# A change to a kernel

A Trainium2 kernel in raw Bass. Each change is traced through the code before it is run; then its result is given, and at the end why.

## The inputs

From the reference program:

~~~python
D_MODEL = 1024
BATCH = 1
SEQ = 512
DEPTH = 2
N_MIXERS = 2
N_NSA_LAYERS = (DEPTH + 1) // 2
N_HGRN_LAYERS = DEPTH // 2
NSA_HEADS = 16
NSA_KV_GROUPS = 4
NSA_GROUP_SIZE = NSA_HEADS // NSA_KV_GROUPS
NSA_HEAD_DIM = D_MODEL // NSA_HEADS
NSA_Q_DIM = NSA_HEADS * NSA_HEAD_DIM
NSA_KV_DIM = NSA_KV_GROUPS * NSA_HEAD_DIM
NSA_IN_DIM = NSA_Q_DIM + 6 * NSA_KV_DIM + 3 * NSA_HEADS
CMP_BLOCK = 32
CMP_STRIDE = 16
SEL_BLOCK = 64
N_SELECT = 8
WINDOW = 512
Q_BLOCK = 32
FORCED_SCORE = 1.0e4
REL_BUCKETS = 32
REL_MAX_DISTANCE = 1024
HGRN_EXPAND = 128
HGRN_HEADS = D_MODEL // HGRN_EXPAND
HGRN_KEY_DIM = HGRN_EXPAND
HGRN_VALUE_DIM = D_MODEL // HGRN_HEADS
HGRN_F_DIM = HGRN_HEADS * HGRN_KEY_DIM
HGRN_IN_DIM = 2 * HGRN_F_DIM + 2 * D_MODEL
HGRN_CHUNK = 32
MOE_GROUPS = 4
MOE_EXPERTS_PER_GROUP = 4
MOE_EXPERTS = MOE_GROUPS * MOE_EXPERTS_PER_GROUP
MOE_TOP_K = 2
MOE_FF = 512
MOE_ROW_BLOCK = 128
NORM_EPS = 1e-6
HEAD_DIM = 64
D_FF = 2752
A_HEADS = 6
A_WIDTH = 384
def setup_inputs(seed=0):
    out = dict(first_inputs(seed))
    for name, value in second_inputs(seed + 1).items():
        if name != "x":
            out[name + "_2"] = value
    return out
def setup_inputs(seed=0):
    import zlib
    import numpy as np
    out = dict(_drawn_inputs(seed))
    spreads = {}
    factors = {'norm_g': 3.33,
     'nsa_q_gain': 8.0,
     'nsa_k_gain': 8.0,
     'nsa_cmp_pe': 6.578,
     'hgrn_lower_bounds': 7.655,
     'hgrn_out_gain': 6.9,
     'ffn1_norm_2': 3.292,
     'rwkv_a0_2': 2.866,
     'rwkv_k_k_2': 8.0,
     'rwkv_k_a_2': 4.81,
     'rwkv_ln_w_2': 5.805,
     'rwkv_ln_b_2': 8.0,
     'rwkv_vres_mu_2': 44.427,
     'rwkv_v0_2': 67.989,
     'dsa_kv_norm_2': 8.0,
     'ffn2_norm_2': 4.671,
     'final_norm_2': 22.117}
    for name, (base, spread) in spreads.items():
        noise = np.random.default_rng([zlib.crc32(name.encode()), seed]).standard_normal(out[name].shape)
        drawn = base * np.exp(spread * noise) if base else spread * noise
        out[name] = jnp.asarray(drawn.astype(out[name].dtype))
    for name, factor in factors.items():
        out[name] = (out[name] * factor).astype(out[name].dtype)
    return out
~~~

## The kernel

This version passes the check below. Parts that the changes do not touch are left out, as marked.

~~~python
from contextlib import ExitStack
from itertools import chain
import numpy as np
import concourse.bass as bass
from concourse import mybir
ALU = mybir.AluOpType
ACT = mybir.ActivationFunctionType
F32 = mybir.dt.float32
F32R = mybir.dt.float32r
I32 = mybir.dt.int32
AX = mybir.AxisListType.X
NEG = -1.0e30
# ... lines 13 to 15 left out
SLOT = 4096
ARENA = 26240
# ... lines 18 to 23 stand in the diff
         ("vmu", 1), ("w0", 6), ("a0", 6), ("lora", 768), ("kk", 6), ("ka", 6), ("rk", 6), ("lnw", 6),
# ... lines 25 to 49 left out
    def mark(self, *key):
        self.n += self.step
        if key:
            self.table[key] = self.n
        return self.sem, self.step
    def also(self, *key):
        self.table[key] = self.n
    def at(self, *key):
        return self.sem, self.table[key] if self.final else 0
# ... lines 59 to 61 left out
    def wait_ge(self, sem, value):
        if value > self.known.get(id(sem), 0):
            self.known[id(sem)] = value
            self.e.wait_ge(sem, value)
    def chain(self):
        self.wait_ge(self.sem, self.n)
class Count:
    def op(self, *args, **kw):
        return self
    then_inc = wait_ge = dma_start = indirect_dma_start = matmul = transpose = activation = op
# ... lines 72 to 81 left out
    def take(self, key, *ends):
        i = self.n % len(self.bufs)
        self.n += 1
        self.place[key], self.before_it[key], self.ends[i] = i, self.ends[i], ends
        return self.bufs[i]
    def buf(self, key):
        return self.bufs[self.place.get(key, 0)]
    def before(self, key):
        return [signal.at(*event) for signal, *event in self.before_it[key]]
# ... lines 91 to 93 left out
def by_halves(x):
    return x.rearrange("p (a b) -> p b a", a=2)
# ... lines 96 to 110 left out
def build(nc, T, out):
    ctx = ExitStack()
    with ctx:
# ... lines 114 to 117 left out
        def both(name, n):
            with nc.sbuf_tensor(name, [128, n], F32) as a:
                pass
            return a, sb(name + "_r", [128, n], F32R)
        slot_bufs = [sb(f"slot{i}", [128, SLOT])[:, :] for i in range(NSLOT)]
        xT = sb("xT", [128, 8, 512])
        hflat, hflat_r = both("hT", 4096)
# ... lines 125 to 134 left out
        arena, arena_r = both("arena", ARENA)
        psum = [ctx.enter_context(nc.psum_tensor(f"ps{i}", [128, 512], F32)) for i in range(8)]
# ... lines 137 to 143 stand in the diff
        consts_in, x_in, inputs_in = (Signal(sem(n), 16) for n in ("consts_in", "x_in", "inputs_in"))
# ... lines 145 to 149 left out
        rows_out = [Signal(sem(f"rows_out{i}"), 16) for i in range(2)]
        combined = [Signal(sem(f"combined{i}"), 16) for i in range(8)]
# ... lines 152 to 167 left out
            def take(self, key, *ends):
                return all_banks.take((self.stage, key), *ends)
            def buf(self, key):
                return all_banks.buf((self.stage, key))
            def before(self, key):
                return all_banks.before((self.stage, key))
# ... lines 174 to 183 left out
            def r(self, *shape):
                self.at += -self.at % 64
                return self.f(*shape, of=arena_r)
            def f(self, *shape, of=arena):
                n = int(np.prod(shape))
                assert self.at + n <= self.end, (self.at, n, self.end)
                ap = of[:, self.at:self.at + n]
                self.at += n
                if len(shape) == 2:
                    ap = ap.rearrange("p (a b) -> p a b", a=shape[0])
                if len(shape) == 3:
                    ap = ap.rearrange("p (a b c) -> p a b c", a=shape[0], b=shape[1])
                return ap
# ... lines 197 to 199 left out
        def cn(name):
            o, w = COFF[name]
            return const[:, o:o + w]
        ident, ones, blk = cn("ident"), cn("ones"), cn("blk")
# ... lines 204 to 225 left out
        def fetch(s, key, src, cols, *ends):
            buf, arrived = slots.take(key, *ends)
            for end in slots.before(key):
                sp.wait_ge(*end)
            s.dma_start(buf[:, 0:cols], src).then_inc(*arrived.mark(*key))
        def fetch_job(s, c, j):
            n = c.last_piece(j)
            fetch(s, (c.name, "job", j), c.jobs[j][0], c.jobs[j][1], (act, c.name, "hi", n), (dve, c.name, "lo", n))
        def fetch_jobs(s, c):
            for j in range(len(c.jobs)):
                fetch_job(s, c, j)
# ... lines 237 to 252 left out
        def cut_lo(v, c, i):
            c, i = cut_at(c, i)
            if c is None:
                return
            j, off, w = c.pieces[i]
            src, _ = slots.buf((c.name, "job", j))
            hi, lo = pairs.buf((c.name, i))
            dve.wait_ge(*act.at(c.name, "hi", i))
            v.tensor_tensor(lo[:, 0:w], src[:, off:off + w], hi[:, 0:w].bitcast(F32), ALU.subtract) \
                .then_inc(*dve.mark(c.name, "lo", i))
        def lin3_pe(p, c, ps, pieces, name, count, rh, rl, end, kt=8, ready=None, first=0, stacked=False):
# ... lines 264 to 305 left out
        def tok3_pe(p, c, ps, pieces, name, width, rh, rl, end, ready=None):
# ... lines 307 to 324 left out
        def busy_pe(p, bank, count):
            for _ in range(count):
                p.matmul(bank, ident, const[:, 0:bank.shape[-1]], start=True, stop=True, skip_group_check=True)
# ... lines 328 to 339 left out
        def rms_act(a, name, ps, m, dst, bias=None, split=False):
# ... lines 341 to 355 left out
        def rms_dve(v, name, m, dst, gain, bias=None, lo=None):
# ... lines 357 to 476 left out
        early, late = adas[0:4], adas[4:]
# ... lines 478 to 533 left out
        ar = Arena()
        Rb = ar.f(16, 512)
        pre.slices = [(arena[:, 4096 + i * SLOT:4096 + (i + 1) * SLOT], weights_in[NSLOT + i]) for i in range(4)]
        ar = Arena(20480)
# ... lines 538 to 541 left out
        pre.ps = Banks("pre")
        pre.cuts = None
# ... lines 544 to 637 left out
        ar = Arena()
        ar.at = 8192
        nsa.hl = Arena().r(8, 512)
        nsa.q = ar.f(8, 512)
        nsa.ks, nsa.kw = ar.f(2, 512), ar.f(2, 512)
# ... lines 643 to 648 left out
        mark = ar.at
# ... lines 650 to 652 left out
        nsa.cuts = Cuts("nsa", [tiles_job(T["nsa"][i]) for i in range(4)]
                        + [tiles_job(T["nsa"][5][:, 0:1024], n=1), rows_job(T["nsa"][4], 512)])
        nsa.ps = Banks("nsa")
# ... lines 656 to 851 left out
        ar.at = mark
        att = Stage("att")
        att.scores = ring([ar.f(2, 512) for _ in range(4)])
        att.turned = ring([ar.f(2, 512) for _ in range(3)])
# ... lines 856 to 858 left out
        att.ps = banks(0, 1, 2, 3, 4, 5)
        att.ada = banks(6)
        att.out = banks(7)
        att.lo = arena_r[:, 8192:12288].rearrange("p (k t) -> p k t", k=8)
# ... lines 863 to 940 left out
        def att_act(a, cuts):
            edge(act, "att")
            extra = ada_act(a, att.ada, late)
            def exps(u):
# ... lines 945 to 949 left out
                else:
                    w = (qt + 1) * 128
                    for half in range(2):
                        act.wait_ge(*dve.at("att", "biased", u, half))
                        a.activation(pb[:, half, 0:w], pb[:, half, 0:w], ACT.Exp, scale=-1.0, bias=c[:, half:half + 1],
                                     accum_out=c[:, 8 + half:9 + half]).then_inc(*act.mark("att", "exp", u))
# ... lines 956 to 981 left out
        def att_dve(v, cuts):
# ... lines 983 to 1022 left out
            def scale(u):
# ... lines 1024 to 1119 left out
        def moe_plan(l, resid):
# ... lines 1121 to 1131 left out
            m.ext = [ar.f(SLOT) for _ in range(4)]
            m.rows = by4(m.ext[2])
            m.lg = ar.f(4, 20)
            m.root, m.rs, m.warm = ar.f(4), ar.f(4), ar.f(1)
# ... lines 1136 to 1142 stand in the diff
            m.row_end = lambda t4, hf: (act if t4 else dve).at(m.name, "row", t4, hf)
# ... lines 1144 to 1152 left out
            m.Lt = arena_r[:, ar.at:ar.at + 1024].rearrange("p (a b) -> p a b", a=8)
            assert ar.at + 1024 <= 5 * 4096
            m.xg = [ar.f(1024) for _ in range(2)]
            m.xh, m.xl = ([hflat_r[:, o:o + 1024] for o in (h, 2048 + h)] for h in (0, 1024))
            m.gsb = [ar.f(512) for _ in range(2)]
            m.spare = arena[:, ar.at:ar.at + 512]
# ... lines 1159 to 1164 stand in the diff
            m.steps = [[(t - 1, part, j) for part in range(2) for j in range(4) if 0 <= t - 1 < NB]
# ... lines 1166 to 1168 left out
            m.w = ring(list(zip(slot_bufs + m.ext[0:3], weights_in)))
            m.ps = Banks(m.name)
            m.yd = yrow[l]
            m.l = l
            return m
        def moe_sp(s, m):
            n = m.name
            def rows(*t4s):
                for t4 in t4s:
                    sp.wait_ge(*m.row_end(t4, 1))
                    s.dma_start(hrow[t4 * 128:t4 * 128 + 128, :], m.rows[:, t4, :]).then_inc(*tokens_out.mark(n, "all"))
            expert = {}
            def load(b, i):
                dst, arrived = m.w.take((b, i), (act, n, "hi", b, i, 3), (dve, n, "lo", b, i, 3))
                for e in m.w.before((b, i)):
                    sp.wait_ge(*e)
# ... lines 1185 to 1187 left out
            def up(b):
                if b == NE:
                    sp.wait_ge(*dve.at(n, "experts"))
# ... lines 1191 to 1196 left out
            for i, ends in enumerate(slots.ends):
                for signal, *event in ends:
                    sp.wait_ge(*signal.at(*event))
                load(0, i)
            for eng in (pe, act, dve):
                sp.wait_ge(*eng.at(n, "cuts used"))
# ... lines 1203 to 1205 left out
            sp.wait_ge(*pe.at(n, "row", 3, 1))
            load(1, 1)
            sp.wait_ge(*pe.at(n, "x turned", 0, 1))
            sp.wait_ge(*tokens_out.at(n, "all"))
            sp.wait_ge(*gathered[1].at(n, 1))
# ... lines 1211 to 1215 left out
            for part in range(2):
                sp.wait_ge(*act.at(n, "hi", NB - 1, part, 3))
                sp.wait_ge(*dve.at(n, "lo", NB - 1, part, 3))
# ... lines 1219 to 1260 left out
        def moe_pe(p, m):
# ... lines 1262 to 1339 left out
            def up(b):
                xh, xl = m.xh[b % 2], m.xl[b % 2]
                for side, end in ((0, (act, n, "silu", b)), (1, (dve, n, "gated", b))):
# ... lines 1343 to 1345 left out
                    for j in range(4):
# ... lines 1347 to 1351 left out
                        for u in range(2):
                            k, cs = 2 * j + u, slice(u * 512, u * 512 + 512)
                            ks = slice(k * 128, k * 128 + 128)
                            p.matmul(bank, xh[:, ks], by_halves(hi[:, cs]), start=k == 0, stop=False, skip_group_check=True)
                            p.matmul(bank, xl[:, ks], by_halves(hi[:, cs]), start=False, stop=False, skip_group_check=True)
                            t = p.matmul(bank, xh[:, ks], by_halves(lo[:, cs]), start=False, stop=k == 7, skip_group_check=True)
# ... lines 1358 to 1364 stand in the diff
                pe.wait_ge(*dve.at(n, "a lo", b))
                for k in range(4):
# ... lines 1367 to 1370 left out
                    ks = slice(k * 128, k * 128 + 128)
                    for hf in range(2):
                        cs = slice(hf * 512, hf * 512 + 512)
                        p.matmul(bank[hf], ah[:, ks], by_halves(hi[:, cs]), start=k == 0, stop=False, skip_group_check=True)
                        p.matmul(bank[hf], al[:, ks], by_halves(hi[:, cs]), start=False, stop=False, skip_group_check=True)
# ... lines 1376 to 1385 stand in the diff
                    up(t - 1)
                if t == 1:
# ... lines 1388 to 1407 stand in the diff
            n = m.name
# ... lines 1409 to 1412 left out
        def route_tile_act(a, m, k):
            n = m.name
            act.wait_ge(*m.resid(k))
            a.activation(m.h[:, k, :], xT[:, k, :], ACT.Identity, scale=Acol[:, m.j, k:k + 1]).then_inc(*act.mark(n, "h", k))
# ... lines 1417 to 1431 left out
        def moe_act(a, m, norm=None, cuts=None):
# ... lines 1433 to 1442 left out
            act.wait_ge(*pe.at(n, "cuts used"))
# ... lines 1444 to 1447 left out
            a.activation(m.w2, m.d, ACT.Exp).then_inc(*act.mark(n, "second exp"))
            act.wait_ge(*dve.at(n, "factor"))
            for t4 in range(1, 4):
                for hf in range(2):
                    act.wait_ge(*pe.at(n, "row", t4, hf))
                    a.activation(m.rows[:, t4, hf * 512:hf * 512 + 512], m.rps.buf((t4, hf)), ACT.Copy,
                                 scale=m.rs[:, t4:t4 + 1]).then_inc(*act.mark(n, "row", t4, hf))
            def turned(b, hf):
                return ps.buf(("x", b, hf)) if b else (m.first if hf else m.second).buf(("x", hf))
            def x_hi(b):
                if b > 1:
                    act.wait_ge(*pe.at(n, "used", b - 2, 1, 3))
# ... lines 1460 to 1468 left out
            def silu(b):
                if b > 1:
                    act.wait_ge(*pe.at(n, "a turned", b - 2))
                act.wait_ge(*pe.at(n, "used", b, 0, 3))
                a.activation(m.gsb[b % 2], ps.buf(("up", b, 0)), ACT.Silu).then_inc(*act.mark(n, "silu", b))
            def y(b):
                act.wait_ge(*pe.at(n, "y", b))
                if b > 1:
                    act.wait_ge(*rows_out[b % 2].at(n, b - 2))
                for hf in range(2):
                    a.activation(m.ysb[b % 2][:, hf * 512:hf * 512 + 512], ps.buf(("y", b, hf)), ACT.Copy) \
                        .then_inc(*act.mark(n, "y", b, hf))
# ... lines 1481 to 1486 stand in the diff
                for i in range(len(m.steps[t])):
# ... lines 1488 to 1498 stand in the diff
                    if i == 9 and t == NB:
# ... lines 1500 to 1516 stand in the diff
                for dt in range(8):
                    norm_act(a, norm, dt)
        def route_early_dve(v, m):
            n = m.name
            shift = modv[:, m.j, 0:8]
            v.tensor_tensor(m.shifts, m.router, shift.unsqueeze(2).to_broadcast([128, 8, 20]), ALU.mult).then_inc(*dve.mark())
            v.tensor_tensor(m.diag, ident.unsqueeze(1).to_broadcast([128, 8, 128]),
                            shift.unsqueeze(2).to_broadcast([128, 8, 128]), ALU.mult).then_inc(*dve.mark(n, "shift diagonal"))
        def moe_dve(v, m, norm=None, cuts=None):
# ... lines 1526 to 1529 left out
            def tt(o, x, y, op, *key):
                dve.chain()
                v.tensor_tensor(o, x, y, op).then_inc(*dve.mark(*key))
# ... lines 1533 to 1538 left out
            def stt(o, x, s1, y, op0, op1, *key):
                dve.chain()
                v.scalar_tensor_tensor(out=o, in0=x, scalar=s1, in1=y, op0=op0, op1=op1).then_inc(*dve.mark(*key))
# ... lines 1542 to 1583 left out
            for hf in range(2):
                hs = slice(hf * 512, hf * 512 + 512)
                dve.wait_ge(*act.at(n, "shift row", hf))
                dve.wait_ge(*pe.at(n, "row", 0, hf))
                v.scalar_tensor_tensor(out=m.rows[:, 0, hs], in0=m.rps.buf((0, hf)), scalar=m.rs[:, 0:1],
                                       in1=m.shift_row[:, hs], op0=ALU.mult, op1=ALU.add).then_inc(*dve.mark(n, "row", 0, hf))
            bank = m.second.buf("ranks")
            dve.wait_ge(*pe.at(n, "ranks"))
            rank, iota = bank[:, 0:64].rearrange("p (a e) -> p a e", a=4), cn("iota")
# ... lines 1593 to 1615 left out
            for jj in range(2):
                tt(m.Rt[:, 4 * jj:4 * jj + 4, :], m.Rt[:, 4 * jj:4 * jj + 4, :].bitcast(F32),
                   cn("tid").unsqueeze(2).to_broadcast([128, 4, NB + 1]), ALU.mult)
            tt(m.Lt, iota.unsqueeze(1).to_broadcast([128, 8, 128]), m.lo.unsqueeze(2).to_broadcast([128, 8, 128]), ALU.is_equal,
               n, "one hot")
            ahead = iter([piece for step in m.steps for piece in step][len(m.early):])
            moe_lo(v, m, next(ahead))
            nx = NB - NE
            tt(m.cmpb, iota[:, 0:nx].unsqueeze(2).to_broadcast([128, nx, 16]), m.end.unsqueeze(1).to_broadcast([128, nx, 16]),
               ALU.is_ge)
            reduce(m.ebf, m.cmpb, ALU.add)
# ... lines 1627 to 1642 stand in the diff
                for hf in range(2):
                    hs = slice(hf * 512, hf * 512 + 512)
                    dve.wait_ge(*act.at(n, "x hi", b, hf))
                    v.tensor_tensor(m.xl[b % 2][:, hs], turned(b, hf), m.xh[b % 2][:, hs].bitcast(F32),
                                    ALU.subtract).then_inc(*dve.mark(n, "x lo", b, hf))
            def a_lo(b):
                dve.wait_ge(*act.at(n, "a hi", b))
                v.tensor_tensor(m.al[b % 2], ps.buf(("a", b)), m.ah[b % 2].bitcast(F32), ALU.subtract) \
                    .then_inc(*dve.mark(n, "a lo", b))
            def gated(b):
                dve.wait_ge(*act.at(n, "silu", b))
# ... lines 1654 to 1659 stand in the diff
                    dve.wait_ge(*pe.at(n, "index"))
                    copy(m.idx, m.rps.buf("index")[:, 0:NB], n, "index")
                for i in range(len(m.steps[t])):
                    piece = next(ahead, None)
# ... lines 1664 to 1671 left out
                    if i == 7 and t == 1:
# ... lines 1673 to 1701 stand in the diff
                onto(1, dt)
# ... lines 1703 to 1705 left out
        def moe_pool(g, m):
# ... lines 1707 to 1709 left out
            for b in range(1, NB):
                if b > 2:
                    pool.wait_ge(*pe.at(n, "x turned", b - 2, 1))
# ... lines 1713 to 1727 stand in the diff
        ar = Arena()
# ... lines 1729 to 1732 left out
        ar = Arena(4 * 4096)
        hg.R0, hg.rows = ar.f(2, 8, 128), ar.f(2, 8, 128)
        hg.spans = Arena(5 * 4096).r(1024)
        ar = Arena(5 * 4096 + 1024)
        hg.places = ar.f(320)
        hg.after, hg.diag1 = hg.places[:, 0:128], hg.places[:, 288:320]
# ... lines 1739 to 1743 left out
        ar = Arena(ARENA - 4096)
        hg.hi, hg.kx = [ar.r(4, 128) for _ in range(2)], [ar.f(512) for _ in range(2)]
        hg.AT, hg.ke, hg.sq, hg.St = ar.f(512), ar.f(384), ar.f(512), [ar.f(128) for _ in range(3)]
        hg.X = [hflat[:, i * 2048:i * 2048 + 2048] for i in range(2)]
        hg.cuts = Cuts("hgrn", [rows_job(T["hgrn"][i], 512) for i in range(4)]
                       + [tiles_job(T["hgrn"][4 + i]) for i in range(4)])
        hg.ps = Banks("hgrn")
# ... lines 1751 to 1755 left out
        hg.cuts.next = hg.out
# ... lines 1757 to 1760 left out
        def chunk_x(g, c):
# ... lines 1762 to 1767 stand in the diff
            s.dma_start(hg.places, T["spans"][:, 1024:1344]).then_inc(*places_in.mark("all"))
            for j in range(2, 8):
                fetch_job(s, hg.cuts, j)
            fetch_jobs(s, hg.out)
        def hg_sums_pe(p, m):
# ... lines 1773 to 1785 left out
            for t4 in range(4):
                t = p.matmul(bank[:, t4:t4 + 1], m.gsb[1][:, t4 * 128:t4 * 128 + 128], corners, start=True, stop=True,
# ... lines 1788 to 1795 stand in the diff
            a.activation(hg.t2, hg.t2, ACT.Exp).then_inc(*act.mark("hgrn", "bound exp"))
            a.activation(hg.root, eps[:, 0:1].to_broadcast([128, 4]), ACT.Sqrt).then_inc(*act.mark())
# ... lines 1798 to 1807 left out
        def hg_bounds_dve(v):
            v.tensor_tensor(hg.lb, sm("hl0"), sm("hl1"), ALU.max).then_inc(*dve.mark())
            dve.chain()
            v.tensor_tensor(hg.t1, sm("hl0"), hg.lb, ALU.subtract).then_inc(*dve.mark())
            v.tensor_tensor(hg.t2, sm("hl1"), hg.lb, ALU.subtract).then_inc(*dve.mark("hgrn", "bound less top"))
            dve.wait_ge(*act.at("hgrn", "bound exp"))
            dve.chain()
            v.tensor_tensor(hg.lb, hg.t1, hg.t2, ALU.add).then_inc(*dve.mark())
            dve.chain()
            v.reciprocal(hg.oml, hg.lb).then_inc(*dve.mark())
            dve.chain()
            v.tensor_tensor(hg.lb, hg.t2, hg.oml, ALU.mult).then_inc(*dve.mark())
            dve.chain()
            v.tensor_tensor(hg.oml, hg.t1, hg.oml, ALU.mult).then_inc(*dve.mark("hgrn", "bounds"))
# ... lines 1822 to 1852 left out
        def hg_proj_act(a):
# ... lines 1854 to 1867 left out
            for s_ in range(4):
                hs = slice(4 * (s_ % 2), 4 * (s_ % 2) + 4)
# ... lines 1870 to 1880 left out
                for t4 in range(4):
                    if s_ < 2:
                        bank = by4(hg.ps.buf(("hgrn", "f", s_, t4)))
                        act.wait_ge(*pe.at("hgrn", "f", s_))
                        a.activation(chunk_of(hg.L, hs, t4), bank, ACT.Sigmoid).then_inc(*act.mark())
# ... lines 1886 to 1898 left out
                if s_ > 1:
                    act.wait_ge(*dve.at("hgrn", "f", s_ - 2))
                    a.activation(hg.L[:, hs, :], hg.L[:, hs, :], ACT.Ln).then_inc(*act.mark("hgrn", "log", s_ - 2))
# ... lines 1902 to 1910 left out
        def hg_proj_dve(v):
# ... lines 1912 to 1916 left out
            v.tensor_tensor(by4(m.gsb[0]), ident.unsqueeze(1).to_broadcast([128, 4, 128]),
                            hg.rs.unsqueeze(2).to_broadcast([128, 4, 128]), ALU.mult).then_inc(*dve.mark("hgrn", "factor diagonal"))
# ... lines 1919 to 1933 left out
            for s_ in range(4):
                hs = slice(4 * (s_ % 2), 4 * (s_ % 2) + 4)
# ... lines 1936 to 2183 left out
            def y_hi(h):
                act.wait_ge(*dve.at("hgrn", "y", h))
                a.activation(hg.Lr[:, h, :], hg.q[:, h, :], ACT.Copy).then_inc(*act.mark("hgrn", "y hi", h))
# ... lines 2187 to 2285 left out
                v.tensor_copy(hg.ss[:, 4 * h:4 * h + 4], hg.misc.buf(("sums", h))[:, 0:4]).then_inc(*dve.mark("hgrn", "sums", h))
# ... lines 2287 to 2290 left out
            def y(h):
                dve.wait_ge(*pool.at("hgrn", "gated", h))
                dve.wait_ge(*pe.at("hgrn", "spread", h))
                v.scalar_tensor_tensor(out=hg.q[:, h, :], in0=hg.q[:, h, :], scalar=sm("out_gain"),
                                       in1=hg.misc.buf(("spread", h)), op0=ALU.mult, op1=ALU.mult) \
                    .then_inc(*dve.mark("hgrn", "y", h))
            def y_lo(h):
                dve.wait_ge(*act.at("hgrn", "y hi", h))
                v.tensor_tensor(hg.ktr[:, h, :], hg.q[:, h, :], hg.Lr[:, h, :].bitcast(F32), ALU.subtract) \
                    .then_inc(*dve.mark("hgrn", "y lo", h))
# ... lines 2301 to 3127 left out
            def take(key, *end):
                bank = ps.take(key, *end)
                for e in ps.before(key):
                    pe.wait_ge(*e)
                return bank
# ... lines 3133 to 3238 left out
            def tt(o, x, y, op, *key):
                dve.chain()
                v.tensor_tensor(o, x, y, op).then_inc(*dve.mark(*key))
# ... lines 3242 to 3311 left out
            def take(what, end):
                bank = [m.cps.take((what, i, r), end(r)) for r in range(2)]
                for r in range(2):
                    for e in m.cps.before((what, i, r)):
                        pe.wait_ge(*e)
                return bank
# ... lines 3318 to 3438 left out
        def chunks_pe(p, m):
            n, ps = m.name, m.cps
            def take(key, *end):
                bank = ps.take(key, *end)
                for e in ps.before(key):
                    pe.wait_ge(*e)
                return bank
            for c in range(8):
# ... lines 3447 to 3456 left out
                if c < 7:
# ... lines 3458 to 3460 left out
                    for h in range(6):
                        hs, o = slice(h * 64, h * 64 + 64), slice(h // 2 * 64, h // 2 * 64 + 64)
# ... lines 3463 to 3468 left out
                for h in range(6):
                    hs = slice(h * 64, h * 64 + 64)
# ... lines 3471 to 3474 left out
                if c < 7:
                    pe.wait_ge(*act.at(n, "U", c))
                    for h in range(6):
                        hs, o = slice(h * 64, h * 64 + 64), slice(h // 2 * 64, h // 2 * 64 + 64)
# ... lines 3479 to 3537 left out
        PARTS = [(j, ks, t) for j in range(2) for ks in ((4, 5, 6, 7), (3, 0, 1, 2)) for t in range(4)]
        def out_part_pe(p, m, s):
            n, c = m.name, m.out
            j, ks, t = PARTS[s]
# ... lines 3542 to 3591 left out
        def mix_out_act(a, m):
# ... lines 3593 to 3615 left out
            for s in range(4, 16):
                cut_hi(a, c, s + 3)
                j, ks, t = PARTS[s]
                if ks[0] == 3:
                    norm_act(a, m.after, 4 * j + t)
        def mix_out_dve(v, m):
# ... lines 3622 to 3656 left out
            for s in range(4, 16):
                cut_lo(v, c, s + 3)
                j, ks, t = PARTS[s]
# ... lines 3660 to 3699 left out
        def mix_out_sp(s, m, c):
            for j, name in enumerate((" chunks", " rwkv norm")):
                for eng in (pe, act, dve):
                    sp.wait_ge(*eng.at("edge", m.name + name))
# ... lines 3704 to 3707 left out
        fin.ps = Banks("fin")
# ... lines 3709 to 3720 left out
        def fin_sp(s):
            for k in range(8):
                sp.wait_ge(*dve.at("fin", k))
                s.dma_start(out[:, k, :], fin.o[:, k, :]).then_inc(*result_out.mark("all"))
            sp.wait_ge(*result_out.at("all"))
        nsa_res = res_plan("nsa out", [T["nsa_out"][i] for i in range(2)], banks(0, 1, 2, 5, 6, 7))
        moes = [moe_plan(0, lambda k: dve.at("nsa out", "out", k)), moe_plan(1, lambda k: dve.at("hgrn", "out", k))]
        ffns = [[ffn_plan(0, 0, "f1n", lambda k: dve.at("moe1", "out", k)),
# ... lines 3729 to 3736 left out
        ffns[0][1].cuts.next = ffns[1][0].cuts
        def sync_program(s):
            pre_sp(s, nsa.cuts)
            nsa_proj_sp(s)
            for j, sl in chain(*late):
                fetch(s, ("ada", j, sl), T["ada"][j * 6 + sl], SLOT, (pe, "ada", j, sl))
            fetch_jobs(s, nsa_res.cuts)
            moe_sp(s, moes[0])
# ... lines 3745 to 3751 stand in the diff
            fin_sp(s)
# ... lines 3753 to 3912 left out
def lay_out(a):
# ... lines 3914 to 3940 left out
    m1 = _rows(a["moe_w1"]).reshape(32, 1, 128, 4096)
    m3 = _rows(a["moe_w3"]).reshape(32, 1, 128, 4096)
    m2 = _rows(a["moe_w2"]).reshape(32, 1, 128, 4096)
# ... lines 3944 to 4001 left out
def kernel(**inputs):
# ... lines 4003 to 4007 left out
    T = {k[3:]: nc.dram_tensor(k, v.shape, mybir.dt.from_np(v.dtype), kind="ExternalInput").ap()
# ... lines 4009 to 4014 left out
~~~

## The check

Each version is built for the chip and then run in the instruction-level simulator with its race detector on. The run must end, and the outputs must be finite and agree with the reference within bounds. A version can fail by a data race, a semaphore race, a deadlock, NaN or inf, wrong values, a read of memory that it has not written, or a refusal by the build. The simulator fills memory that was never written with NaN and refuses most reads of bytes that still belong to an earlier tile. The race detector takes semaphore waits and drains, with what follows from them, as order. Queue order serves between TensorE's matmuls and transposes, except in the row-tile case below; on another engine it does not order a compute instruction's write after an earlier compute instruction's read, whatever the distance. It also counts as data races, when nothing orders them, two engines on one PSUM bank and 32-partition quadrant, reads included; two matmuls from different row tiles of one tiling mode into one bank and quadrant; and two Pool instructions in which different Q7 cores both read or both write the same 16 partitions, the cores being counted from each operand's start partition. A wait on an engine's compute instruction covers its earlier compute instructions. Most reads of SBUF or PSUM bytes last written under another tensor's name are refused, padding included.

## Change 1, to the kernel above

~~~diff
--- before.py
+++ after.py
@@ -18,6 +18,8 @@
 AEND = ARENA - 2048
 NB = 23
 NE = 16
+TAIL = 2
+NG = NB - TAIL
 SMALL = [("c", 8), ("ada_b", 96), ("norm_g", 32), ("q_gain", 1), ("k_gain", 3), ("pe_k", 32), ("pe_v", 32),
          ("w2k", 128), ("w2v", 128), ("hl0", 8), ("hl1", 8), ("out_gain", 1),
          ("router", 2 * 160), ("f1n", 16), ("mixn", 16), ("f2n", 16), ("finn", 8), ("mu", 20),
@@ -137,7 +139,7 @@
         rdram = nc.dram_tensor("rdram", (16, 640), F32).ap()
         skew = nc.dram_tensor("skew", (16, 128 * 641), F32).ap()
         hrow = nc.dram_tensor("hrow", (512, 1024), F32).ap()
-        yrow = [nc.dram_tensor(f"yrow{i}", (NB * 128, 1024), F32).ap() for i in range(2)]
+        yrow = [nc.dram_tensor(f"yrow{i}", (NG * 128, 1024), F32).ap() for i in range(2)]
         pe, act, dve, pool = (Engine(sem(f"{n}_done")) for n in ("pe", "act", "dve", "pool"))
         sp = Engine(sem("sp_none"))
         weights_in = [Signal(sem(f"weights_in{i}"), 16) for i in range(NSLOT + 5)]
@@ -1136,7 +1138,11 @@
             m.mx, m.ex, m.sg, m.oh = ar.f(4), ar.f(4, 4), ar.f(4), ar.f(4, 4)
             m.el, m.eq, m.count, m.fresh = ar.f(4, 4), ar.f(4, 4), ar.f(16), ar.f(16)
             m.o1, m.o2, m.prod = ar.f(4, 4), ar.f(4, 4), ar.f(4, 16)
-            m.m1, m.m2, m.w1, m.w2, m.d = ar.f(4), ar.f(4), ar.f(4), ar.f(4), ar.f(4)
+            m.m1, m.m2, m.w12, m.d = ar.f(4), ar.f(4), ar.f(8), ar.f(4)
+            m.w1, m.w2, m.kept = m.w12[:, 0:4], m.w12[:, 4:8], ar.f(8)
+            m.late, m.lo1, m.late_lo, m.late_w = ar.f(TAIL, 8), ar.f(8), ar.f(TAIL, 8), ar.f(TAIL, 8)
+            m.gain = ar.f(4)
+            m.spot_lo, m.spot_w, m.share = ar.f(TAIL, 4), ar.f(TAIL, 4), ar.f(TAIL)
             m.H, m.pk = ar.f(2, 64), ar.f(2, 64)
             m.in_blocks, m.in_first = ar.f(8), ar.f(4)
             m.M16, m.nb, m.end, m.jump = ar.f(64), ar.f(16), ar.f(16), ar.f(16)
@@ -1159,6 +1165,14 @@
             assert ar.at + 512 <= 5 * 4096 + 1024
             m.ah, m.al = [ar.r(512) for _ in range(2)], [ar.r(512) for _ in range(2)]
             m.ysb = [ar.f(1024) for _ in range(2)]
+            m.spot_r = [ar.r(512) for _ in range(TAIL)]
+            m.spot = m.xg[(NB - 2) % 2].rearrange("p (a b) -> p a b", a=4 * TAIL)
+            m.summed = m.xg[(NB - 2) % 2][:, 0:512]
+            m.picked = [m.ext[2][:, i * 1024:i * 1024 + 1024] for i in range(4)] + m.xg \
+                + [hflat[:, o:o + 1024] for o in (2048, 3072)]
+            m.sums = [m.ext[0][:, i * 1024:i * 1024 + 1024] for i in range(4)]
+            m.yh, m.yl = ([arena_r[:, o + i * 1024:o + i * 1024 + 1024] for i in range(TAIL)]
+                          for o in (SLOT, SLOT + 2048))
             cut_r = [arena_r[:, 3 * SLOT:3 * SLOT + 2048], arena_r[:, 3 * SLOT + 2048:4 * SLOT],
                      wbuf_r[:, 0:2048], wbuf_r[:, 2048:4096]]
             m.pairs = ring([(x[:, 0:1024], x[:, 1024:2048]) for x in cut_r])
@@ -1358,7 +1372,7 @@
                         t.then_inc(*pe.mark(n, "used", b, side, j))
             def down(b):
                 ah, al = m.ah[b % 2], m.al[b % 2]
-                bank = [ps.take(("y", b, hf), (act, n, "y", b, hf)) for hf in range(2)]
+                bank = [ps.take(("y", b, hf), (act, n, "y", b, hf) if b < NG else (dve, n, "y lo", b)) for hf in range(2)]
                 for hf in range(2):
                     for e in ps.before(("y", b, hf)):
                         pe.wait_ge(*e)
@@ -1376,10 +1390,33 @@
                         t = p.matmul(bank[hf], ah[:, ks], by_halves(lo[:, cs]), start=False, stop=k == 3, skip_group_check=True)
                     t.then_inc(*pe.mark(n, "used", b, 2, k))
                 pe.also(n, "y", b)
+            def turn_spots():
+                bank = [ps.take(("spot", i), (act, n, "share", i), (dve, n, "spot", i)) for i in range(TAIL)]
+                pe.wait_ge(*pool.at(n, "spots"))
+                for i in range(TAIL):
+                    for e in ps.before(("spot", i)):
+                        pe.wait_ge(*e)
+                    for t4 in range(4):
+                        t = p.transpose(bank[i][:, t4 * 128:t4 * 128 + 128], m.spot[:, 4 * i + t4, :], ident)
+                    t.then_inc(*pe.mark(n, "spot turned", i))
+            def put(i, hf, dt):
+                o, ks, hs = dt % 2 * 256, slice(dt * 128, dt * 128 + 128), slice(hf * 256, hf * 256 + 256)
+                bank = ps.buf(("out", hf, dt // 2))[:, o:o + 256]
+                pe.wait_ge(*dve.at(n, "y lo", NG + i))
+                p.matmul(bank, m.yh[i][:, ks], by_halves(m.spot_r[i][:, hs]), start=i == 0 and dt % 2 == 0, stop=False,
+                         skip_group_check=True)
+                p.matmul(bank, m.yl[i][:, ks], by_halves(m.spot_r[i][:, hs]), start=False, stop=False, skip_group_check=True)
+            def turn_sums(t4, dt):
+                o = dt % 2 * 256 + t4 % 2 * 128
+                pe.wait_ge(*dve.at(n, "mixed", t4))
+                return p.matmul(ps.buf(("out", t4 // 2, dt // 2))[:, o:o + 128], m.sums[t4][:, dt * 128:dt * 128 + 128], ident,
+                                start=False, stop=True, is_transpose=True, skip_group_check=True)
             index()
             for t in range(NB + 2):
                 if 1 < t < NB:
                     turn_x(t)
+                if t == NB:
+                    turn_spots()
                 if 1 <= t - 2 < NB - 1:
                     turn_a(t - 2)
                 if 0 <= t - 1 < NB:
@@ -1388,20 +1425,24 @@
                     turn_x(1)
                 if 0 <= t - 2:
                     down(t - 2)
-            out = [[ps.take(("out", hf, i), (dve, n, "out" if hf else "half", 2 * i + 1)) for i in range(4)] for hf in range(2)]
             for hf in range(2):
                 for i in range(4):
-                    for e in ps.before(("out", hf, i)):
+                    ps.take(("out", hf, i), (dve, n, "out" if hf else "half", 2 * i + 1))
+            for hf in range(2):
+                for dt in range(8):
+                    for e in ps.before(("out", hf, dt // 2)):
                         pe.wait_ge(*e)
-            busy_pe(p, out[0][0], 12)
-            for t4 in range(4):
-                pe.wait_ge(*dve.at(n, "mixed", t4))
-                for dt in range(8):
-                    o = dt % 2 * 256 + t4 % 2 * 128
-                    p.transpose(out[t4 // 2][dt // 2][:, o:o + 128], m.ext[t4][:, dt * 128:dt * 128 + 128], ident) \
-                        .then_inc(*pe.mark(n, "turned", t4, dt))
-                if t4 < 3:
-                    busy_pe(p, out[1][3][:, 384:512], 4)
+                    put(0, hf, dt)
+            for dt in range(8):
+                put(1, 0, dt)
+                turn_sums(0, dt)
+                turn_sums(1, dt).then_inc(*pe.mark(n, "turned", 0, dt))
+            for dt in range(8):
+                put(1, 1, dt)
+            for dt in range(8):
+                turn_sums(2, dt)
+            for dt in range(8):
+                turn_sums(3, dt).then_inc(*pe.mark(n, "turned", 1, dt))
             if m.l == 0:
                 hg_sums_pe(p, m)
         def route_early_act(a, m):
@@ -1481,6 +1522,25 @@
             def y_out(b):
                 act.wait_ge(*act.at(n, "y", b, 1))
                 a.dma_start(m.yd[b * 128:b * 128 + 128, :], m.ysb[b % 2]).then_inc(*rows_out[b % 2].mark(n, b))
+            def spots():
+                for i in range(TAIL):
+                    act.wait_ge(*pe.at(n, "spot turned", i))
+                    if i:
+                        act.chain()
+                    a.activation(m.summed, ps.buf(("spot", i)), ACT.Copy, accum_out=m.share[:, i:i + 1]) \
+                        .then_inc(*act.mark(n, "share", i))
+            def y_hi(b):
+                act.wait_ge(*pe.at(n, "y", b))
+                act.wait_ge(*dve.at(n, "lo", NB - 1, 2, 3))
+                act.wait_ge(*act.at(n, "share", b - NG))
+                for hf in range(2):
+                    a.activation(m.yh[b - NG][:, hf * 512:hf * 512 + 512], ps.buf(("y", b, hf)), ACT.Copy,
+                                 scale=m.share[:, b - NG:b - NG + 1]).then_inc(*act.mark(n, "y hi", b, hf))
+            def weighted(t4):
+                y0 = m.picked[2 * t4]
+                act.wait_ge(*pool.at(n, "kept"))
+                act.wait_ge(*combined[2 * t4].at(n))
+                a.activation(y0, y0, ACT.Copy, scale=m.kept[:, t4:t4 + 1]).then_inc(*act.mark(n, "weighted", t4))
             for t in range(NB + 2):
                 if t == 0:
                     x_hi(0)
@@ -1488,11 +1548,13 @@
                     piece = next(ahead, None)
                     if piece is not None:
                         moe_hi(a, m, piece)
-                    if i == 0 and t > 2:
+                    if i == 0 and 2 < t < NG + 3:
                         y(t - 3)
                     if i == (6 if t == 1 else 1) and t < NB:
                         x_hi(t)
-                    if i == 2 and t > 2:
+                    if i == 1 and t == NB:
+                        spots()
+                    if i == (1 if t == NG + 2 else 2) and 2 < t < NG + 3:
                         y_out(t - 3)
                     if i == 2 and 1 < t <= NB:
                         a_hi(t - 2)
@@ -1500,17 +1562,16 @@
                         a_hi(t - 1)
                     if i == 4 and 0 < t <= NB:
                         silu(t - 1)
-            y(NB - 1)
-            y_out(NB - 1)
+            y_hi(NG)
+            weighted(0)
+            weighted(1)
+            y_hi(NB - 1)
+            weighted(2)
+            weighted(3)
             for i in range(4 if m.l else 3):
                 cut_hi(a, cuts, i)
             if m.l == 0:
                 hg_bounds_act(a)
-            act.wait_ge(*dve.at(n, "mix weights"))
-            for t4 in range(4):
-                y0 = m.ext[t4][:, 0:1024]
-                act.wait_ge(*combined[2 * t4].at(n))
-                a.activation(y0, y0, ACT.Copy, scale=m.w1[:, t4:t4 + 1]).then_inc(*act.mark(n, "weighted", t4))
             if m.l == 0:
                 hg_squares_act(a, m)
             if norm is not None:
@@ -1627,16 +1688,31 @@
             ts(m.ebf, m.ebf, NE - 1.0, None, ALU.min, None)
             copy(m.ebi, m.ebf, n, "experts")
             def mix_weights():
+                stt(m.in_blocks, m.hi, NG - 0.5, m.in_blocks, ALU.is_lt, ALU.mult)
+                yield
                 ts(m.in_blocks, m.in_blocks, 128.0, None, ALU.mult, None)
+                yield
                 copy(m.slot_i, m.in_blocks)
                 dve.wait_ge(*act.at(n, "group exp"))
+                yield
                 reduce(m.sg, m.ex, ALU.add)
+                yield
                 invert(m.sg)
                 dve.wait_ge(*act.at(n, "second exp"))
+                yield
                 ts(m.d, m.w2, 1.0, None, ALU.add, None)
+                yield
                 invert(m.d)
+                yield
                 tt(m.w1, m.d, m.sg, ALU.mult)
+                yield
                 tt(m.w2, m.w2, m.w1, ALU.mult, n, "mix weights")
+            def spots():
+                for i in range(TAIL):
+                    dve.wait_ge(*act.at(n, "share", i))
+                    v.tensor_scalar(m.spot_r[i].rearrange("p (h a b) -> p h a b", h=2, a=2),
+                                    ps.buf(("spot", i)).rearrange("p (h b a) -> p h a b", h=2, a=2), 0.0, None, ALU.is_gt) \
+                        .then_inc(*dve.mark(n, "spot", i))
             def turned(b, hf):
                 return ps.buf(("x", b, hf)) if b else (m.first if hf else m.second).buf(("x", hf))
             def x_lo(b):
@@ -1654,6 +1730,7 @@
                 dve.wait_ge(*pe.at(n, "used", b, 1, 3))
                 v.tensor_tensor(m.gsb[b % 2], m.gsb[b % 2], ps.buf(("up", b, 1)), ALU.mult) \
                     .then_inc(*dve.mark(n, "gated", b))
+            mixing = mix_weights()
             for t in range(NB + 2):
                 if t == 0:
                     x_lo(0)
@@ -1673,29 +1750,42 @@
                         gated(0)
                     if i == 8 and t <= NB:
                         gated(t - 1)
-            mix_weights()
-            for i in range(4 if m.l else 3):
-                cut_lo(v, cuts, i)
-            if m.l == 0:
-                hg_bounds_dve(v)
+                    if i == 10 and 2 <= t < 12:
+                        next(mixing, None)
+                    if i == 1 and t == NB:
+                        spots()
+            def y_lo(b):
+                for hf in range(2):
+                    hs = slice(hf * 512, hf * 512 + 512)
+                    dve.wait_ge(*act.at(n, "y hi", b, hf))
+                    v.scalar_tensor_tensor(out=m.yl[b - NG][:, hs], in0=ps.buf(("y", b, hf)), scalar=m.share[:, b - NG:b - NG + 1],
+                                           in1=m.yh[b - NG][:, hs].bitcast(F32), op0=ALU.mult, op1=ALU.subtract) \
+                        .then_inc(*dve.mark(n, "y lo", b))
             def mixed(t4):
-                y0, y1 = m.ext[t4][:, 0:1024], m.ext[t4][:, 1024:2048]
+                y0, y1 = m.picked[2 * t4:2 * t4 + 2]
                 dve.wait_ge(*act.at(n, "weighted", t4))
                 dve.wait_ge(*combined[2 * t4 + 1].at(n))
-                v.scalar_tensor_tensor(out=y0, in0=y1, scalar=m.w2[:, t4:t4 + 1], in1=y0, op0=ALU.mult, op1=ALU.add) \
+                v.scalar_tensor_tensor(out=m.sums[t4], in0=y1, scalar=m.kept[:, 4 + t4:5 + t4], in1=y0, op0=ALU.mult, op1=ALU.add) \
                     .then_inc(*dve.mark(n, "mixed", t4))
             def onto(hf, dt):
                 ts = slice(256 * hf, 256 * hf + 256)
-                dve.wait_ge(*pe.at(n, "turned", 2 * hf + 1, dt | 1))
+                dve.wait_ge(*pe.at(n, "turned", hf, dt | 1))
                 v.scalar_tensor_tensor(out=xT[:, dt, ts], in0=ps.buf(("out", hf, dt // 2))[:, dt % 2 * 256:dt % 2 * 256 + 256],
                                        scalar=modv[:, m.j, 16 + dt:17 + dt], in1=xT[:, dt, ts], op0=ALU.mult, op1=ALU.add) \
                     .then_inc(*dve.mark(n, "out" if hf else "half", dt))
+            y_lo(NG)
             mixed(0)
             mixed(1)
+            y_lo(NB - 1)
+            for i in range(4 if m.l else 3):
+                cut_lo(v, cuts, i)
             for dt in range(8):
                 onto(0, dt)
-            mixed(2)
+                if dt == 3:
+                    mixed(2)
             mixed(3)
+            if m.l == 0:
+                hg_bounds_dve(v)
             for dt in range(8):
                 if norm is not None and dt > 1:
                     norm_dve(v, norm, dt - 2)
@@ -1713,15 +1803,44 @@
                 g.indirect_dma_start(m.xg[b % 2], None, hrow,
                                      bass.IndirectOffsetOnAxis(ap=m.idx[:, b:b + 1], axis=0)) \
                     .then_inc(*gathered[b % 2].mark(n, b))
-            pool.wait_ge(*dve.at(n, "mix weights"))
-            pool.wait_ge(*pe.at(n, "y", NB - 1))
+            spots_pool(g, m)
             for i in range(2):
-                pool.wait_ge(*rows_out[i].at(n, NB - 1 - (NB - 1 - i) % 2))
+                pool.wait_ge(*rows_out[i].at(n, NG - 1 - (NG - 1 - i) % 2))
+            pool.wait_ge(*pe.at(n, "x turned", NB - 1, 1))
+            pool.wait_ge(*act.at(n, "share", TAIL - 1))
+            pool.wait_ge(*pe.at(n, "used", NG, 1, 3))
+            pool.wait_ge(*dve.at(n, "lo", NG - 1, 2, 3))
             for i in range(8):
                 jj, t4 = i % 2, i // 2
-                g.indirect_dma_start(m.ext[t4][:, jj * 1024:jj * 1024 + 1024], None, m.yd,
+                g.indirect_dma_start(m.picked[i], None, m.yd,
                                      bass.IndirectOffsetOnAxis(ap=m.sl_i[jj][:, t4:t4 + 1], axis=0)) \
                     .then_inc(*combined[i].mark(n))
+        def spots_pool(g, m):
+            n, iota = m.name, cn("iota")
+            def both(x):
+                return x.unsqueeze(1).to_broadcast([128, TAIL, 8])
+            def tt(o, x, y, op, *key):
+                pool.chain()
+                g.tensor_tensor(o, x, y, op).then_inc(*pool.mark(*key))
+            pool.wait_ge(*dve.at(n, "mix weights"))
+            for i in range(TAIL):
+                g.tensor_scalar(m.late[:, i, :], m.hi, float(NG + i), None, ALU.is_equal).then_inc(*pool.mark())
+            g.tensor_scalar(m.lo1, m.lo, 1.0, None, ALU.add).then_inc(*pool.mark())
+            g.tensor_scalar(m.kept, m.hi, NG - 0.5, None, ALU.is_lt).then_inc(*pool.mark())
+            tt(m.late_lo, m.late, both(m.lo1), ALU.mult)
+            tt(m.late_w, m.late, both(m.w12), ALU.mult)
+            tt(m.kept, m.kept, m.w12, ALU.mult, n, "kept")
+            tt(m.spot_lo, m.late_lo[:, :, 0:4], m.late_lo[:, :, 4:8], ALU.add)
+            tt(m.spot_w, m.late_w[:, :, 0:4], m.late_w[:, :, 4:8], ALU.add)
+            pool.chain()
+            g.tensor_scalar(m.spot_lo, m.spot_lo, 1.0, None, ALU.subtract).then_inc(*pool.mark())
+            pool.wait_ge(*pe.at(n, "x turned", NB - 2, 1))
+            pool.chain()
+            for i in range(TAIL):
+                for t4 in range(4):
+                    g.tensor_scalar(m.spot[:, 4 * i + t4, :], iota, m.spot_lo[:, i, t4:t4 + 1], m.spot_w[:, i, t4:t4 + 1],
+                                    ALU.is_equal, ALU.mult) \
+                        .then_inc(*pool.mark(n, "spots"))
         hg = Stage("hgrn")
         hg.hl = Arena(ARENA - 4096).r(8, 512)
         hg.root, hg.rs = tiny[:, 44:48], tiny[:, 48:52]
@@ -1762,6 +1881,7 @@
             return hg.X[g].rearrange("p (l c t) -> p l c t", l=4, c=4)[:, :, c, :]
         def hg_sp(s):
             fetch_job(s, hg.cuts, 0)
+            sp.wait_ge(*combined[7].at("moe0"))
             fetch_job(s, hg.cuts, 1)
             sp.wait_ge(*dve.at("moe0", "out", 7))
             s.dma_start(hg.raw, T["spans"][:, 0:1024]).then_inc(*spans_in.mark("all"))
@@ -1788,8 +1908,8 @@
                              skip_group_check=True)
             t.then_inc(*pe.mark("hgrn", "x col"))
         def hg_sq(m, k, hf):
-            o = k % 2 * 512 + hf * 256
-            return m.xg[k // 2 % 2][:, o:o + 256]
+            o = k % 4 * 512 + hf * 256
+            return m.ext[1][:, o:o + 256] if hf else m.ext[2][:, o:o + 256]
         def hg_bounds_act(a):
             act.wait_ge(*dve.at("hgrn", "bound less top"))
             a.activation(hg.t1, hg.t1, ACT.Exp).then_inc(*act.mark())
@@ -3745,7 +3865,11 @@
             hg_sp(s)
             moe_sp(s, moes[1])
             for l in range(2):
-                fetch_jobs(s, ffns[l][0].cuts)
+                fetch_job(s, ffns[l][0].cuts, 0)
+                if l == 0:
+                    sp.wait_ge(*combined[7].at("moe1"))
+                for j in range(1, len(ffns[l][0].cuts.jobs)):
+                    fetch_job(s, ffns[l][0].cuts, j)
                 mix_proj_sp(s, mixes[l])
                 mix_out_sp(s, mixes[l], mixes[l].out)
                 fetch_jobs(s, ffns[l][1].cuts)
~~~

### Trace

1. Hunks in order.
- Constants: TAIL=2, NG=21.
- `yrow` shrinks to 21*128=2688 rows.
- `moe_plan`: small tiles, `w12`, `spot_r` (2 x 512, F32R). `spot`/`summed` go on `xg[1]` ((23-2)%2=1). `picked` uses ext[2], xg and hflat 2048:4096. `sums` use ext[0], `yh`/`yl` use ext[1].
- PE: `down` has new bank ends; `turn_spots`, `put` and `turn_sums` are new; `busy_pe` goes.
- ACT: `spots`, `y_hi`, moved `weighted`.
- DVE: `mix_weights` becomes a generator; `spots`, `y_lo`, `mixed` into `sums`, bounds later.
- Pool: `spots_pool`, new waits before the combining gathers.
- SP: `combined[7]` waits before job 1. `hg_sq` moves to ext[1]/ext[2].

2. Algebra. Block 21 or 22 holds position `lo`. `late_lo` is `late*(lo+1)`. A token's two experts lie in different blocks, so the sum minus 1 is `lo` or -1, and `iota == -1` never holds. `spot` is [token, position] times weight. After the transpose each row has at most one nonzero, so `share` is that weight and `is_gt 0` is the indicator. An empty position has share 0 and adds 0.

3. Column order. The `spot_r` write puts input b*2+a at a*128+b, and `by_halves` over 256 reads b-major, a inner, which restores token order. The output slice is 256 wide at `dt%2*256`, as `onto` reads it.

4. Gather indices. `in_blocks` is multiplied by `hi < 20.5`, so late slots become row 0. Early ones stay below 2688, and `kept` zeroes the late weights. Row 0 is written and finite.

5. Generator count. Yields follow stt, ts, copy, reduce, invert, ts, invert, tt: eight, so nine `next` calls finish it. Trips t=2..11 at `i == 10` give ten. Does i reach 10? steps[t] has 8 pieces of block t-1, plus evidently 4 of part 2 of block t-2 (line partly left out). "mix weights" is marked near t=10, well before Pool needs it.

6. Weight ring against picks. NSLOT is hidden. `load(1, 1)` precedes the `tokens_out` wait, so it cannot land in ext[2], which is `m.rows`. A fit is two slots, ring of 5, order (0,0),(0,1),(1,0),(1,1),(0,2),(2,0)... Then (b,0) is index 3b-1, (b,1) 3b and (b-1,2) 3b+1. Modulo 5, (22,0)=65 is slot 0, (22,1)=66 slot 1, (21,2)=67 ext[0], (22,2)=68 ext[1], and (20,2)=64 ext[2]. Pool waits `dve lo NG-1,2,3` = (20,2,3), exactly ext[2]'s last reader, and `lo` itself waits for `hi`. A ring of six would leave a later weight there; the SP waits for parts 0 and 1 of NB-1 (freeing two slots) also favour five.

7. Other picks. xg[0] held block 22: `x turned, NB-1, 1`. xg[1] held spot/summed: `share, TAIL-1` follows `spot turned 1`. hflat 2048:3072 is xh[1] and 3072:4096 xl[1], last used by block 21: `used, NG, 1, 3`. `rows_out`: i=0 gives 20, i=1 gives 19, the last two stores. All are covered.

8. `spot` on xg[1]. Pool writes after `x turned, 21`, and PE had waited for that gather. ACT writes `summed` (0:512) after `spot turned 0`; the i=1 transposes read 512:1024. The second `summed` write is preceded by `act.chain()`. Pool's dependent instructions chain, and every operand starts at partition 0.

9. `yh`/`yl`/`sums`. ext[1] held (22,2): `y_hi` waits `lo, NB-1, 2, 3`. `yl` is written after `y hi`, inheriting that. `sums[0]` overwrites ext[0]; DVE waits `weighted 0`, which follows ACT's wait on that same last lo, so the earlier DVE reads are ordered too. PE reads `yh` under arena_r and `sums` under arena, the names that wrote them.

10. PSUM ring. Each t from 2 to 22 takes 7 banks: x(2), a, up(2), y(2). At t=23 spots replace x. spot 0 follows y(19,1) by eight takes and spot 1 follows x(22,0), both released at t=22. `out` takes all eight; the ones from y(21), y(22) wait for `y lo`. DVE and ACT reach `y lo 22` through combined[0..3] without needing any `put`. Pool's gathers need only earlier PE work. No cycle.

11. Accumulation. `put(0,hf,even)` starts and clears the bank's bits; odd dt finds them clear and overwrites. put(1) adds. `turn_sums` is an fp32 transpose with start=False. The Trainium skill says 1- and 2-byte transposes never add, and describes fp32 transposes as setting bits, so the fp32 form adding is the consistent reading. `turned, hf, dt|1` completes the bank before `onto`.

12. ACT and DVE tail. y_hi(21), weighted 0,1, y_hi(22), weighted 2,3, cuts, bounds against y_lo(21), mixed 0,1, y_lo(22), cut_lo, onto(0) with mixed(2), mixed(3), bounds. `cut_lo` waits for ACT after combined[6]: satisfiable. `bound less top` comes after mixed(3), whose weighted(3) is earlier on ACT. Fine.

13. SP wait. Only pieces of job 0 are cut before combined[7] (0..3 at most), if a job has four pieces. The key `"moe0"` matches `mark(n)`. No loop.

14. `hg_sq`. hf=0 writes ext[2] 0:1792, over picked[0] and picked[1], read before "half". hf=1 writes ext[1], over yh, read before `turned 1`. The reuse period is still 4. The waits in the squares and the placement of `hg.raw` are left out.

15. Space. ext ends at 16384 if the arena starts at 0. After xg, gsb, ah/al, ysb and spot_r the sum is start+8192. With the printed assert `ar.at + 512 <= 5 * 4096 + 1024` the small tiles may take up to 1536 words. The `Arena` end and many small tiles are hidden. `spot_r` may lie under `hg.hl` at 22144; a write to it after only "half" would meet put(1,1), but that line is unseen.

16. Forecast: the riskiest new access is the combining gather into ext[2] while PE still works on blocks 21 and 22; `pool.wait_ge(*dve.at(n, "lo", NG - 1, 2, 3))` closes it. Remaining risks are the hidden arena total, hg.hl overlap and the accumulating transpose. No printed line gives a failure, so a pass is expected.

Verdict before the run: it passes the check (chance of passing: 72 in 100).

### Result

The version passed the check. It also gave the right result on a Trainium2 chip.

## Why change 1 passed

A near version failed with a data race:

~~~text
PsumBankConflict: PSUM bank conflict (core 0): DVE READ(ps6) and the earlier Activation READ(ps6) both use PSUM bank 6, partitions 0-31, and nothing orders them: the earlier instruction is Activation instruction #871 and engine DVE is only synchronized with Activation instructions through #870.
Prior Instruction I-25459 : ACT Activation out=[dt.float32@arena_set+18647:[[26240, 128], [1, 512]], dt.float32@arena_set+16777:[[26240, 128], [1, 1]]] in=[dt.float32@ps6_set:[[512, 128], [1, 512]], 0, 1, 0] func=ActivationFunctionType.Copy  update:S[act_done]++1
[cut]
~~~

From that version to this one:

~~~diff
--- before.py
+++ after.py
@@ -1710,5 +1710,5 @@
             def spots():
                 for i in range(TAIL):
-                    dve.wait_ge(*pe.at(n, "spot turned", i))
+                    dve.wait_ge(*act.at(n, "share", i))
                     v.tensor_scalar(m.spot_r[i].rearrange("p (h a b) -> p h a b", h=2, a=2),
                                     ps.buf(("spot", i)).rearrange("p (h b a) -> p h a b", h=2, a=2), 0.0, None, ALU.is_gt) \
~~~

The easiest place to break was the pair of engines that both read the turned spots. ACT reads `ps.buf(("spot", i))` in full for `accum_out=m.share[:, i:i + 1]`, and DVE reads the same bank for the `ALU.is_gt` that fills `m.spot_r[i]`. Both calls stand at `i == 1 and t == NB`. Here `dve.wait_ge(*act.at(n, "share", i))` puts DVE's read after ACT's instruction on that bank. Transitively it also follows PE's transposes, since ACT waited for `"spot turned", i`.

In the near version DVE waited for `pe.at(n, "spot turned", i)` alone, so both engines were released by the same PE mark. The message names that pair: DVE READ(ps6) against Activation READ(ps6), with DVE synchronized only through #870 while the read was #871. `func=ActivationFunctionType.Copy` with a second output of one column is the share instruction.

The rule comes from the check as stated, the message and the Trainium skill's PSUM page: two engines may not use one bank and quadrant at once, reads against reads included. The page reports ScalarE and VectorE reads colliding on the chip; the near version there is not run. `y_lo` shares banks with `y_hi` too, and waits for `"y hi", b, hf` first.

The trace in hindsight. The forecast was right. The decisive pair was never examined, however: step 8 follows ACT's share instructions only for their writes to SBUF, step 10 only counts the spot banks and their release, and step 16 named the gather into ext[2] as riskiest. The pass settles the doubts of step 15: the message puts `m.summed`, so `xg[1]`, at 18647, `xg[0]` at 17623, and the 8192 words from there end near 25815, below 26240; `spot_r`, the last of them, does lie within the words of `hg.hl` (22144 to 26240), and no race between the two was reported. The correct values on the chip agree with step 11's accumulating fp32 transpose, a reading the skill page only suggested, but do not settle it. Step 6's two slots and ring of five, and step 5's count of pieces, rested on left-out lines.

To carry over. When a change gives a PSUM bank two reading engines, check for a wait of one on the other's instruction; a shared wait on the PE that filled the bank orders neither reader.
